# A change to a kernel

A Trainium2 kernel in raw Bass. Each change is traced through the code before it is run; then its result is given, and at the end why.

## The inputs

From the reference program:

~~~python
D_MODEL = 2048
BATCH = 1
SEQ = 256
DEPTH = 2
DEC_BATCH = 8
DEC_SEQ = 16
PAST_LEN = 128
CHUNK = 64
N_EVEN = (DEPTH + 1) // 2
N_ODD = DEPTH // 2
EPS = 1e-6
A_HEADS = 4
A_WIDTH = D_MODEL
A_HEAD_DIM = A_WIDTH // A_HEADS
GMLP_CHUNK = 128
B_HEADS = 8
B_DK = D_MODEL // B_HEADS
B_DV = D_MODEL // B_HEADS
B_WIDTH = B_HEADS * B_DV
ROPE_BASE = 10000.0
C_HEADS = 8
C_DK = D_MODEL // C_HEADS
C_DV = 2 * C_DK
C_WIDTH = C_HEADS * C_DV
GLA_RANK = 16
GLA_GATE_NORM = 16.0
GLA_BLOCK = 16
E_SPLITS = [A_WIDTH, A_WIDTH, A_WIDTH, B_HEADS * B_DK, B_HEADS * B_DK, B_WIDTH, B_WIDTH]
E_IN = sum(E_SPLITS)
E_MIX = A_WIDTH + B_WIDTH
O_SPLITS = [C_HEADS * C_DK, C_HEADS * C_DK, C_WIDTH, C_WIDTH, GLA_RANK]
O_IN = sum(O_SPLITS)
O_MIX = C_WIDTH
kernel_name = 'streaming_gmlp_retnet_gla_adaln'
_drawn_inputs = setup_inputs
def setup_inputs(seed: int = 0) -> dict:
    key = jax.random.key(seed)
    ks = jax.random.split(key, 24)
    f32 = jnp.float32
    nrm = lambda k, shape, s: jax.random.normal(k, shape, f32) * s
    return {
        'x_prompt': nrm(ks[0], (BATCH, SEQ, D_MODEL), 1.0),
        'x_sample': nrm(ks[1], (DEC_BATCH, DEC_SEQ, D_MODEL), 1.0),
        'state_ret': nrm(ks[2], (N_EVEN, DEC_BATCH, B_HEADS, B_DK, B_DV), B_DK ** -0.5),
        'state_gla': nrm(ks[3], (N_ODD, DEC_BATCH, C_HEADS, C_DK, C_DV), C_DK ** -0.5),
        'c_prompt': nrm(ks[4], (BATCH, D_MODEL), 1.0),
        'c_sample': nrm(ks[5], (DEC_BATCH, D_MODEL), 1.0),
        'norm_g': 1.0 + nrm(ks[6], (DEPTH, D_MODEL), 0.02),
        'w_mod': nrm(ks[7], (DEPTH, D_MODEL, 3 * D_MODEL), D_MODEL ** -0.5),
        'b_mod': nrm(ks[8], (DEPTH, 3 * D_MODEL), 0.02),
        'w_in_e': nrm(ks[9], (N_EVEN, D_MODEL, E_IN), D_MODEL ** -0.5),
        'gmlp_ln_g': 1.0 + nrm(ks[10], (N_EVEN, A_WIDTH), 0.02),
        'gmlp_ws': nrm(ks[11], (N_EVEN, A_HEADS, GMLP_CHUNK, GMLP_CHUNK), GMLP_CHUNK ** -0.5),
        'gmlp_bs': 1.0 + nrm(ks[12], (N_EVEN, A_HEADS, GMLP_CHUNK), 0.02),
        'ret_norm_g': 1.0 + nrm(ks[13], (N_EVEN, B_DV), 0.02),
        'w_out_e': nrm(ks[14], (N_EVEN, E_MIX, D_MODEL), E_MIX ** -0.5),
        'w_in_o': nrm(ks[15], (N_ODD, D_MODEL, O_IN), D_MODEL ** -0.5),
        'w_gk2': nrm(ks[16], (N_ODD, GLA_RANK, C_HEADS * C_DK), GLA_RANK ** -0.5),
        'b_gk': nrm(ks[17], (N_ODD, C_HEADS * C_DK), 0.02),
        'gla_norm_g': 1.0 + nrm(ks[18], (N_ODD, C_DV), 0.02),
        'w_out_o': nrm(ks[19], (N_ODD, O_MIX, D_MODEL), O_MIX ** -0.5),
        'final_g': 1.0 + nrm(ks[20], (D_MODEL,), 0.02),
    }
def setup_inputs(seed=0):
    import zlib
    import numpy as np
    out = dict(_drawn_inputs(seed))
    spreads = {}
    factors = {'gmlp_ln_g': 23.303,
     'gmlp_bs': 19.395,
     'ret_norm_g': 27.508,
     'b_gk': 4.852,
     'gla_norm_g': 100.645,
     'final_g': 23.025}
    for name, (base, spread) in spreads.items():
        noise = np.random.default_rng([zlib.crc32(name.encode()), seed]).standard_normal(out[name].shape)
        drawn = base * np.exp(spread * noise) if base else spread * noise
        out[name] = __import__('jax').numpy.asarray(drawn.astype(out[name].dtype))
    for name, factor in factors.items():
        out[name] = (out[name] * factor).astype(out[name].dtype)
    return out
~~~

## The kernel

This version passes the check below. Parts that the changes do not touch are left out, as marked.

~~~python
from contextlib import ExitStack
import numpy as np
import concourse.bass as bass
from concourse import mybir
from concourse.alu_op_type import AluOpType as ALU
F32 = mybir.dt.float32
F32R = mybir.dt.float32r
U8 = mybir.dt.uint8
ACT = mybir.ActivationFunctionType
P = 128
D = 2048
KT = D // P
NB = 8
LS = 16
NT = 3
NTOK = NT * P
SMP = 2 * P
W = 512
PAST = 128
A_HEADS, B_HEADS, C_HEADS = 4, 8, 8
DK = 256
DVB, DVC = 256, 512
KH = DK // P
RANK = 16
GATE = 1 / 16.0
# ... lines 26 to 30 left out
LEAD = 16
AHEAD = 3
N_GM = 128
R_RT, R_GL = N_GM // NSLOT, N_GM // NSLOT + 40
NBATCH = 4
# ... lines 36 to 40 left out
IN_HEAD = [[[], [8], [9, 10]], [[11], [12], [13]], [[16], [17], [18]], [[19], [20], [21]]]
IN_OUT = [[14, 15], [22, 23]]
BATCH = {}
for q in range(N_MOD):
    for b in range(NBATCH):
# ... lines 46 to 51 stand in the diff
A_GM, A_RT, A_GL = 0, 20, 44
Y_GM, Y_RT, Y_GL = 0, 16, 32
O_GM, O_RT, O_GL = 0, 8, 16
Z_RT, Z_GL = NT * A_HEADS, NT * (A_HEADS + B_HEADS)
YB = 8
NST = 4
CH_RT, CH_GL = 4, 8
N_RT = CH_RT * B_HEADS
HC_PW, HC_Q, HC_Q2, HC_K, HC_KE, HC_KO, HC_S = 0, 3, 6, 9, 11, 12, 13
def build(nc, a, consts, outs):
    y_p, y_s, ret_p, ret_s, gla_p, gla_s, gmlp_v = outs
    gate_dram = nc.dram_tensor("gate_rows", [2, NC9, D], F32, kind="Internal").ap()
# ... lines 64 to 70 left out
    with ExitStack() as ctx:
# ... lines 72 to 77 left out
        acc = bank("acc", [P, NT, W])
        T = [bank("turn0", [P, W]), bank("turn1", [P, W])]
        SC = bank("scores", [P, W])
        OB = [bank("mixed0", [P, W]), bank("mixed1", [P, W])]
# ... lines 82 to 101 left out
        def carve(at, *shape):
            v = work[:, at:at + int(np.prod(shape))]
            if len(shape) == 2:
                v = v.rearrange("p (a b) -> p a b", a=shape[0])
            if len(shape) == 3:
                v = v.rearrange("p (a b c) -> p a b c", a=shape[0], b=shape[1])
            return v
# ... lines 109 to 135 left out
        vb, wb = carve(5776, NT, DVB), carve(6544, NT, DVB)
        onb = carve(7312, NT, DVB)
# ... lines 138 to 157 left out
        wc = [carve(7444, W), carve(7956, W), carve(3348, W)]
        sTc = carve(8468, W)
        flat = [t[:, :, :].rearrange("p a b -> p (a b)")[:, 0:KT * RANK].rearrange("p (k c) -> p k c", k=KT) for t in yT]
        wlr = flat
# ... lines 162 to 167 stand in the diff
            xT_full h_prompt h_done hT_hi_done hT_done
            ln_in wcur_done va_done va_out mix_full mix_done z_tanh y_done yb_full yb_hi yb_lo g_in x_added
# ... lines 170 to 176 stand in the diff
        main_in = [sem(f"main_in{k}") for k in range(NSLOT)]
        mod_in = [sem(f"mod_in{k}") for k in range(len(MT))]
        st_in = [sem(f"st_in{i}") for i in range(NST)]
        st_out = [sem(f"st_out{i}") for i in range(NST)]
        def at_least(eng, sm, n):
            if not isinstance(n, int) or n > 0:
                eng.wait_ge(sm, n)
        def acc_ready(eng, t, ai, r, j=3):
# ... lines 185 to 214 left out
        def walk(eng, e):
# ... lines 216 to 240 left out
            def out_panel(kind, ph, pn, before, edge=False):
                kb, r, ai, yi, oi = {
# ... lines 243 to 281 left out
        def _(sp):
            def load(r, j, src):
                if isinstance(r, int) and r == R_RT:
                    sp.wait_ge(s["lo_ready"], N_GM - 3 + (2, 0, 3, 1)[j])
                else:
                    sp.wait_ge(s["lo_ready"], 4 * r + (j - 3))
                if not isinstance(r, int):
# ... lines 289 to 293 left out
                    sp.dma_start(dst, part).then_inc(raw_in[j], 16)
            def load_main(n, src):
                if n in (8, 9):
                    sp.wait_ge(s["mod_used"], max(nb for nb in range(8 * NBATCH) if SLOT[nb] == 0) + 1)
# ... lines 298 to 303 stand in the diff
                at_least(sp, s["mod_used"], LAST[nb] + 1)
                if nb == 3:
                    sp.wait_ge(s["cT_full"], 1)
                for i in range(2):
                    k = 4 * b + 2 * i
                    sp.dma_start(MT[SLOT[nb]][i], w_m[layer][:, k:k + GK, p * W:p * W + W])\
                        .then_inc(mod_in[SLOT[nb]], 16)
# ... lines 311 to 320 left out
            def modulation():
                for m in range(8):
                    for b in range(NBATCH):
# ... lines 324 to 326 left out
                            gmlp_main(0, 0, 0, m - 2)
                        load_batch(m, b)
            def gmlp(h, n0, ai, before):
# ... lines 330 to 344 stand in the diff
                    return v[:, :, :, bass.ds(h * DK, DK)]
                return src
            def ret(h, r, ai, oi, before, mid):
# ... lines 348 to 352 left out
            def gla(h, r, ai, oi, before, mid, first):
# ... lines 354 to 363 left out
            def finish():
                for t in range(NT):
                    dst = y_s.rearrange("b l d -> (b l) d") if t == 2 else y_p[0, P * t:P * t + P, :]
                    for c in range(2):
                        sp.wait_ge(s["final_done"], 2 * t + c + 1)
                        sp.dma_start(dst[:, D // 2 * c:D // 2 * c + D // 2], x[:, t, D // 2 * c:D // 2 * c + D // 2])\
                            .then_inc(s["y_out"], 16)
                sp.wait_ge(s["y_out"], 32 * NT)
                sp.wait_ge(s["va_out"], 16 * A_HEADS)
                sp.wait_ge(s["gate_out"], 16 * len(GATES))
                sp.wait_ge(s["pst_out"], 16 * (B_HEADS + C_HEADS))
                for i in range(NST):
                    sp.wait_ge(st_out[i], 16 * (B_HEADS + 2 * C_HEADS))
# ... lines 377 to 379 left out
        def _(pool):
            def start():
# ... lines 382 to 385 left out
                pool.drain()
# ... lines 387 to 405 left out
            def rsqrt(n, t0=0, t1=NT):
                pool.wait_ge(s["ms_done"], n)
                pool.tensor_tensor(rstd[:, t0:t1], ms[:, t0:t1], neg_half[:, t0:t1], ALU.pow).then_inc(s["rstd_done"], 1)
# ... lines 409 to 430 left out
            def products(ai, y, gate_tile):
                for t in range(NT):
                    pool.wait_ge(acc_out[t], ai + LEAD)
                    pool.tensor_tensor(y[:, t, :], y[:, t, :], gate_tile(t), ALU.mult).then_inc(s["y_done"], 1)
            def gmlp(h, n0, ai, before):
                at_least(pool, s["va_done"], h * NT + LEAD)
                if h == 0:
                    pool.wait_ge(s["mod_used"], 8 * NBATCH)
                pool.dma_start(ln_g, a["gmlp_ln_g"][0, h * W:h * W + W].partition_broadcast(P)).then_inc(s["ln_in"], 16)
# ... lines 440 to 446 left out
                for q in IN_HEAD[h][1]:
                    gate_store(q)
                pool.wait_ge(s["mix_done"], h * NT + NT + LEAD)
                products(ai + 3, ug, lambda t: wz[:, t, :])
                for q in IN_HEAD[h][2]:
                    gate_store(q)
            def gm_out(ph, pn, n, ai, yi, oi, before):
                out("gm", pn, ph * 8, None, ai, yi, oi, False, before)
                if pn == 2:
# ... lines 456 to 483 stand in the diff
                for dst, src in ((cs, consts["cos"]), (sn, consts["sin"]), (mask01, consts["mask01"]),
                                 (hc_all, consts["hc"]), (ret_g, a["ret_norm_g"][0].partition_broadcast(P))):
                    pool.dma_start(dst, src).then_inc(s["rt_const"], 16)
                gate_store(IN_OUT[1][1])
                pool.wait_ge(s["gate_out"], 16 * len(GATES))
                for dst, src in ((smask, consts["scan_mask"]), (parity, consts["parity"]),
                                 (gla_g, a["gla_norm_g"][0].partition_broadcast(P))):
                    pool.dma_start(dst, src).then_inc(s["gl_const"], 16)
                pool.dma_start(wlr_raw, w_o[:, :, 12288:12288 + RANK]).then_inc(s["lrw_in"], 16)
            def ret_piece(st, h, c):
# ... lines 494 to 506 left out
            def st_store(piece, dst, h, c, sc, n):
                pool.wait_ge(s["up_done"], sc * 2 + 2)
                apart(pool)
                pool.dma_start(piece(dst, h, c), state[c % NST][:, :].rearrange("p (b v) -> p b v", b=n))\
                    .then_inc(st_out[c % NST], 16)
            def spread_q(q_samples):
                for b2 in range(2):
                    qv = q_samples.rearrange("p k (b c l) -> p k b c l", c=2, l=LS)[:, :, :, b2, :]
                    dst = qmask[:, :, :, :].rearrange("p k (b c) l -> p k b c l", c=2)[:, :, :, b2, LS * b2:LS * b2 + LS]
                    for kt in range(KH):
                        last = pool.tensor_copy(dst[:, kt], qv[:, kt])
                last.then_inc(s["qm_done"], 1)
            def ret(h, r, ai, oi, before, mid):
                for c in range(CH_RT):
                    st_load(ret_piece, st_r, h, c, 4)
# ... lines 522 to 525 left out
                apart(pool)
                spread_q(qkT[:, 0:KH, SMP:NTOK])
                pool.wait_ge(s["pst_done"], h + 1)
                apart(pool)
# ... lines 530 to 548 stand in the diff
            def gate_weights(h):
                pool.dma_start(gkw[0:RANK, :], a["w_gk2"][0, :, bass.ds(h * DK, DK)]).then_inc(s["gkw_in"], 16)
                pool.dma_start(gkw[RANK:RANK + 1, :], a["b_gk"][:, bass.ds(h * DK, DK)]).then_inc(s["gkw_in"], 16)
            def gla(h, r, ai, oi, before, mid, first):
                for c in range(NST):
                    st_load(gla_piece, st_g, h, c, 2)
                if first:
                    rsqrt(2 + A_HEADS + B_HEADS, 0, 2)
# ... lines 557 to 571 left out
                pool.wait_ge(s["dec_done"], h * 5 + 1)
                apart(pool)
                spread_q(qd[:, :, SMP:NTOK])
                if not (isinstance(h, int) and h == C_HEADS - 1):
                    pool.wait_ge(s["gk_full"], h * KH + KH + LEAD)
                    apart(pool)
                    gate_weights(h + 1)
                pool.wait_ge(s["pst_done"], h * KH + (B_HEADS + KH))
                apart(pool)
# ... lines 581 to 594 stand in the diff
            def finish():
                for t in range(NT):
                    rsqrt(4 + A_HEADS + B_HEADS + C_HEADS + t, t, t + 1)
            walk(pool, dict(start=start, modulation=modulation, gmlp=gmlp, gm_out=gm_out, ret_setup=ret_setup, ret=ret, gla=gla,
                          out=out, finish=finish))
        @block.scalar
        def _(act):
            def split(r, j):
                jj, rr = (j + AHEAD) % NSLOT, r + (j + AHEAD) // NSLOT
                act.wait_ge(raw_in[jj], 32 * rr + (32 - 32 * R_RT))
                act.wait_ge(s["w_used"], 4 * r + j + LEAD)
                act.activation(whi[jj][:, :, :], raw[jj][:, :, :], ACT.Copy).then_inc(s["hi_ready"], 1)
# ... lines 607 to 609 left out
            def split_main(n):
                if n >= N_GM:
                    act.wait_ge(raw_in[n - N_GM], 32)
# ... lines 613 to 623 left out
            def panel_out(q):
                act.wait_ge(s["mod_used"], BATCH[q, NBATCH - 1] + 1)
# ... lines 626 to 667 left out
            def turned(before, q0, wide=False):
                kind, h, yi, yb = before
                for q in (q0, q0 + 1):
                    src = turn_bank(kind, q, wide)[:, 0:NTOK].rearrange("p (o n) -> p o n", o=1)
                    act.wait_ge(s["yb_full"], yi + (q + 1))
                    act.activation(yT[0][:, bass.ds(yb + q, 1), :],
                                   src, ACT.Copy, scale=0.5).then_inc(s["yb_hi"], 1)
            def ret_state(before):
                act.wait_ge(s["o_full"], before[1] * 2 + 1)
                act.activation(onb[:, 0:2, :], OB[0][:, :].rearrange("p (t v) -> p t v", t=2), ACT.Copy)\
                   .then_inc(s["rp_done"], 1)
# ... lines 679 to 681 left out
            def gmlp(h, n0, ai, before):
                for p in range(3):
# ... lines 684 to 690 left out
                    for t in range(NT):
                        acc_ready(act, t, ai + p, 0, n + 7)
                        if p == 2:
                            act.activation(wz[:, t, :], acc[:, t, :], ACT.Tanh, scale=0.5).then_inc(s["z_tanh"], 1)
# ... lines 695 to 700 left out
            def gm_out(ph, pn, n, ai, yi, oi, before):
                for g in range(4):
                    split_main(n + g + 3)
                    if g == 1 and before:
                        turned(before, 0, True)
                        turned(before, 2, True)
                        act.wait_ge(s["va_out"], before[1] * 16 + 16)
                if pn % 2:
                    panel_out(IN_OUT[ph][pn // 2])
            def out(kind, pn, kb, r, ai, yi, oi, edge, before, behind=False):
                split(r, 0)
                if edge and kind == "gl":
                    return
                if behind:
# ... lines 715 to 724 stand in the diff
                    act.wait_ge(s["pst_out"], before[1] * 16 + 16)
                split(r, 3)
            def ret(h, r, ai, oi, before, mid):
                split(r, 0)
# ... lines 729 to 734 left out
                for t in range(NT):
                    acc_ready(act, t, ai, r + 1)
                    act.activation(qkr[:, t, :], acc[:, t, :], ACT.Copy).then_inc(acc_out[t], 1)
# ... lines 738 to 745 left out
                if before:
                    act.wait_ge(s["pst_out"], before[1] * 16 + 16)
# ... lines 748 to 756 left out
                for t in range(NT):
# ... lines 758 to 760 left out
                    act.activation(vb[:, t, :], acc[:, t, 0:DVB], ACT.Copy).then_inc(s["v_done"], 1)
                    act.activation(wb[:, t, :], acc[:, t, DVB:W], ACT.Tanh, scale=0.5).then_inc(s["z_tanh"], 1)
            def gla(h, r, ai, oi, before, mid, first):
                def gates():
# ... lines 765 to 767 left out
                    act.drain()
                    act.activation(ee, ee, ACT.Exp, scale=-1.0)
                    act.drain()
# ... lines 771 to 785 left out
                for t in range(NT):
                    acc_ready(act, t, ai, r + 1)
                    act.activation(vc[:, t, :], acc[:, t, :], ACT.Copy).then_inc(acc_out[t], 1)
                if first:
                    gates()
                def factors():
                    act.wait_ge(s["dif_done"], h * 2 + 1)
                    for sign, dst in ((GATE, qd), (-GATE, kd)):
                        act.activation(dst[:, :, 0:SMP], ee[:, :, 0:SMP], ACT.Exp, scale=sign)
                        last = act.activation(dst[:, :, SMP:NTOK], bb[:, :, SMP:NTOK], ACT.Exp, scale=sign)
# ... lines 796 to 856 left out
            def gate_high(h):
                act.wait_ge(s["gkw_in"], h * 32 + 32)
                for p in (0, 32):
                    last = act.activation(gk3[p:p + RANK + 1, :], gkw[0:RANK + 1, :], ACT.Copy)
                last.then_inc(s["gkw_hi"], 1)
            def first_tiles(r):
# ... lines 863 to 886 left out
                for p in (0, 64):
                    last = act.activation(lr3[p:p + RANK, :], OB[0][0:RANK, 0:NTOK], ACT.Copy)
# ... lines 889 to 891 left out
            def level_exp(n):
                w = 64 << n
                v = lev[n % 2].rearrange("p k (n w) -> p k n w", w=w)
                for kt in range(KH):
                    act.activation(v[:, kt, :, 0:w // 2], v[:, kt, :, 0:w // 2], ACT.Exp, scale=-GATE)
                    last = act.activation(v[:, kt, :, w // 2:w], v[:, kt, :, w // 2:w], ACT.Exp, scale=GATE)
# ... lines 898 to 901 left out
        def _(dve):
            def split(r, j):
                jj, rr = (j + AHEAD) % NSLOT, r + (j + AHEAD) // NSLOT
                dve.wait_ge(s["hi_ready"], 4 * rr + (jj + 1))
                dve.tensor_tensor(wlo[jj][:, :, :], raw[jj][:, :, :], whi[jj][:, :, :].bitcast(F32),
                                  ALU.subtract).then_inc(s["lo_ready"], 1)
# ... lines 908 to 963 left out
            def diagonals(t0=0, t1=NT):
                for t in range(t0, t1):
                    last = dve.tensor_scalar(diag[:, t, :], ident[:, :], rstd[:, t:t + 1], None, ALU.mult)
# ... lines 967 to 980 left out
            def selected(q, src):
# ... lines 982 to 989 left out
                last = dve.tensor_tensor(m, src[:, 0:4 * NC9].rearrange("p (c n) -> p c n", c=4),
                                         vec(48 * layer + 4 * p), ALU.add)
                if p >= 4:
                    dve.drain()
                    last = dve.scalar_tensor_tensor(out=m, in0=m, scalar=1.0, in1=vec(96 + KT * layer + 4 * (p - 4)),
# ... lines 995 to 1020 left out
            def turned(before, q0, wide=False):
                kind, h, yi, yb = before
                for q in (q0, q0 + 1):
                    src = turn_bank(kind, q, wide)[:, 0:NTOK].rearrange("p (o n) -> p o n", o=1)
                    dve.wait_ge(s["yb_hi"], yi + (q + 1))
                    dve.scalar_tensor_tensor(out=yT[1][:, bass.ds(yb + q, 1), :],
                                             in0=src, scalar=0.5,
                                             in1=yT[0][:, bass.ds(yb + q, 1), :].bitcast(F32),
                                             op0=ALU.mult, op1=ALU.subtract).then_inc(s["yb_lo"], 1)
            def silu(z0, th, z, t0=0, t1=NT):
                for t in range(t0, t1):
                    dve.wait_ge(s["z_tanh"], z0 + (t + 1))
                    dve.scalar_tensor_tensor(out=th(t), in0=th(t), scalar=1.0, in1=z(t),
                                             op0=ALU.add, op1=ALU.mult).then_inc(acc_out[t], 1)
            def gmlp(h, n0, ai, before):
                dve.wait_ge(s["wsT_done"], 2)
                dve.drain()
# ... lines 1038 to 1046 left out
                def normalise():
# ... lines 1048 to 1051 left out
                    dve.drain()
                def weigh():
                    dve.wait_ge(s["ln_in"], h * 16 + 16)
                    for t in range(NT):
                        dve.tensor_tensor(va[:, t, :], va[:, t, :], ln_g, ALU.mult).then_inc(s["va_done"], 1)
                def mixed():
                    for t in range(NT):
                        dve.wait_ge(s["mix_full"], h * NT + (t + 1) + LEAD)
                        dve.wait_ge(acc_out[t], ai + 2 + LEAD)
                        dve.scalar_tensor_tensor(out=ug[:, t, :], in0=(OB[0], OB[1], SC)[t][:, :],
                                                 scalar=bs_cur[:, t // 2:t // 2 + 1], in1=ug[:, t, :],
                                                 op0=ALU.add, op1=ALU.mult).then_inc(s["mix_done"], 1)
                for p in range(3):
# ... lines 1065 to 1079 left out
                    if p == 2:
                        silu(h * NT, lambda t: wz[:, t, :], lambda t: acc[:, t, :])
                    split_main(n + 10)
            def gm_out(ph, pn, n, ai, yi, oi, before):
                for g in range(4):
                    split_main(n + g + 3)
                    if g == 0 and pn == 0:
                        selected(IN_HEAD[2 * ph + 1][2][0], SC)
                    if g == 0 and pn == 2:
                        selected(IN_OUT[ph][0], T[0])
                    if g == 1 and before:
                        turned(before, 0, True)
                        turned(before, 2, True)
# ... lines 1093 to 1110 stand in the diff
                    dve.tensor_tensor(out_tmp[kind][:, t, :], acc[:, t, :], out_g[g_kind or kind][:, t // 2, :], ALU.mult)\
                       .then_inc(acc_out[t], 1)
            def out(kind, pn, kb, r, ai, yi, oi, edge, before, behind=False):
                split(r, 0)
                if not behind and kind != "gm" and not (isinstance(pn, int) and pn == 0):
                    dve.drain()
                    dve.wait_ge(s["x_added"], oi * NT + LEAD)
                    apart(dve)
                    x_stats(pn - 1)
                if behind:
                    before = None
                if edge:
                    for t in range(2):
                        edge_tile(kind, t, ai, oi, r)
                        if kind == "gl":
                            tile_norm(t, t + 1, 3 + A_HEADS + B_HEADS + C_HEADS + t + 1)
                            dve.wait_ge(s["fg_in"], 16)
# ... lines 1128 to 1133 left out
                    edge_tile(kind, 2, ai, oi, r)
                    if kind == "rt":
                        tile_norm(2, 3, 3 + A_HEADS + B_HEADS, lambda: split(r, 3))
                        diagonals(2, 3)
                    return
                if True:
                    if kind == "rt" and before:
                        ret_norm(before)
                        dve.drain()
                        for t in range(NT):
# ... lines 1144 to 1156 stand in the diff
                    ret_update(before, 2)
                    ret_update(before, 3)
            def ret_update(before, c):
                for i in range(2):
                    dve.wait_ge(s["up_full"], before[1] * (2 * CH_RT) + (2 * c + i + 1))
                    half = state[c][:, W * i:W * i + W]
                    dve.scalar_tensor_tensor(out=half, in0=half, scalar=hc[:, HC_S:HC_S + 1], in1=ret_up_bank(c, i)[:, :],
                                             op0=ALU.mult, op1=ALU.add).then_inc(s["up_done"], 1)
            def ret_norm(before):
                h = before[1]
                dve.wait_ge(s["rp_done"], h + 1)
# ... lines 1168 to 1172 left out
                dve.drain()
                for t in range(NT):
                    dve.scalar_tensor_tensor(out=onb[:, t, :], in0=o_tile(t), scalar=fac[:, t:t + 1], in1=ret_g,
                                             op0=ALU.mult, op1=ALU.mult).then_inc(s["o_done"], 1)
# ... lines 1177 to 1180 left out
            def ret(h, r, ai, oi, before, mid):
# ... lines 1182 to 1199 left out
                dve.drain()
                dve.tensor_copy(hc, hc_all[:, bass.ds(h, 1), :].rearrange("p o c -> p (o c)"))
                for t in range(NT):
                    dve.drain()
# ... lines 1204 to 1209 left out
                    dve.drain()
                    v4 = qkr[:, t, :].rearrange("p (q n) -> p q n", q=4)
                    dve.tensor_tensor(v4, v4, cs[:, t:t + 1, :].to_broadcast([P, 4, P]), ALU.mult)
                    dve.drain()
# ... lines 1214 to 1236 left out
                for n, (c0, c1) in enumerate(((0, 256), (256, 384), (384, 512))):
                    last = dve.scalar_tensor_tensor(out=sTb[:, c0:c1], in0=SC[:, c0:c1],
# ... lines 1239 to 1242 left out
            def first_tiles(r):
                for p in (0, 32, 64):
                    last = dve.tensor_copy(lr3[p:p + 32, :], ident[p:p + 32, (RANK, 0, 64 + RANK)[p // 32]:(RANK, 0, 64 + RANK)[p // 32] + 1].to_broadcast([32, NTOK]))
# ... lines 1246 to 1270 left out
            def level_diff(n):
# ... lines 1272 to 1274 left out
                for kt in range(KH):
                    last = dve.tensor_tensor(v[:, kt], b[:, kt],
# ... lines 1277 to 1279 left out
            def level_mult(n):
# ... lines 1281 to 1284 left out
                for kt in range(KH):
                    dve.tensor_tensor(v[:, kt, :, 0:w // 2], v[:, kt, :, 0:w // 2], k[:, kt, :, 0:w // 2], ALU.mult)
                    last = dve.tensor_tensor(v[:, kt, :, w // 2:w], v[:, kt, :, w // 2:w], q[:, kt, :, w // 2:w],
                                             ALU.mult)
                last.then_inc(s["dec_done"], 1)
            def gla(h, r, ai, oi, before, mid, first):
# ... lines 1291 to 1303 left out
                for kt in range(KH):
                    dve.scalar_tensor_tensor(out=ee[:, kt, :], in0=OB[kt][:, 0:NTOK], scalar=0.0, in1=ee[:, kt, :],
                                             op0=ALU.min, op1=ALU.subtract).then_inc(s["gk_done"], 1)
                dve.drain()
                for kt in range(KH):
                    dve.tensor_tensor_scan(bb[:, kt, :], smask, ee[:, kt, :], 0.0, ALU.mult, ALU.add)
                dve.drain()
                dve.tensor_scalar(bend, bb[:, :, SMP - 1], GATE, None, ALU.mult)
                dve.wait_ge(s["pst_out"], h * 16 + 16 * B_HEADS)
# ... lines 1313 to 1318 left out
                for kt in range(KH):
                    dve.tensor_tensor(e16[:, kt], b16[:, kt], b16[:, kt, :, LS - 1:LS].to_broadcast([P, NB, LS]),
                                      ALU.subtract)
                    last = dve.tensor_tensor(e32[:, kt], b32[:, kt], b32[:, kt, :, 15:16].to_broadcast([P, 8, 32]),
                                             ALU.subtract)
                last.then_inc(s["dif_done"], 1)
# ... lines 1325 to 1332 left out
                dve.wait_ge(s["exp_done"], h * 5 + 4)
                dve.tensor_tensor(qd, qd, qkTc[:, 0:KH, :], ALU.mult)
                dve.tensor_tensor(kd, kd, qkTc[:, KH:2 * KH, :], ALU.mult).then_inc(s["dec_done"], 1)
                level_mult(0)
                level_mult(1)
                dve.tensor_tensor(ee, ee, qkTc[:, KH:2 * KH, :], ALU.mult).then_inc(s["dec_done"], 1)
                split(r + 2, 2)
                split(r + 2, 3)
                dve.wait_ge(s["lev_used"], h + 1)
                level_diff(2).then_inc(s["dif_done"], 1)
                split(r + 3, 0)
                dve.wait_ge(s["exp_done"], h * 5 + 5)
# ... lines 1345 to 1352 left out
                def sample_norm(between):
                    dve.wait_ge(s["o_full"], h * 2 + (2 * B_HEADS + 2))
                    dve.bn_stats(stats[:, 2, 0, :], SC[:, :])
                    norm(1, None, h + (3 + A_HEADS + B_HEADS), between=between)
                    for t in range(NT):
                        dve.scalar_tensor_tensor(out=onc[:, t, :], in0=onc[:, t, :] if t < 2 else SC[:, :],
                                                 scalar=rstd[:, t:t + 1],
                                                 in1=gla_g, op0=ALU.mult, op1=ALU.mult).then_inc(s["o_done"], 1)
                def update(c):
                    for i in range(2):
                        b = gla_sample(c, i)
                        dve.wait_ge(s["up_full"], h * (2 * CH_GL) + (2 * N_RT + 2 * c + i + 1))
                        half = state[c % NST][:, W * i:W * i + W]
                        dve.scalar_tensor_tensor(out=half, in0=half, scalar=eb[:, c // 4, b:b + 1],
                                                 in1=up_bank(c, i)[:, :], op0=ALU.mult, op1=ALU.add)\
                           .then_inc(s["up_done"], 1)
# ... lines 1369 to 1378 stand in the diff
                    update(c)
                    update(c + 1)
                    if c == CH_GL - 2:
                        silu(h * NT + Z_GL, lambda t: wc[t], lambda t: acc[:, t, :])
                    split(r + 4 + c // NSLOT, c % NSLOT + 1)
                    if c == 2:
                        dve.wait_ge(s["op_done"], h * 2 + 2)
                        for t in range(2):
                            dve.bn_stats(stats[:, t, 0, :], onc[:, t, :])
                sample_norm(None)
            def final(t, c):
                part = x[:, t, D // 2 * c:D // 2 * c + D // 2]
                dve.scalar_tensor_tensor(out=part, in0=part, scalar=rstd[:, t:t + 1],
                                         in1=fin_g[:, D // 2 * c:D // 2 * c + D // 2],
                                         op0=ALU.mult, op1=ALU.mult).then_inc(s["final_done"], 1)
# ... lines 1394 to 1400 left out
        def _(pe):
# ... lines 1402 to 1528 left out
            def turned(before):
                kind, h, yi, yb = before
                pe.wait_ge(s["yb_lo"], yi + (2 if kind == "rt" else 4))
# ... lines 1532 to 1536 left out
            def gmlp(h, n0, ai, before):
                def mix():
                    pe.wait_ge(s["va_done"], h * NT + NT + LEAD)
                    pe.wait_ge(s["sel_done"], IN_HEAD[h][1][0] + 1)
# ... lines 1541 to 1563 left out
            def gm_out(ph, pn, n, ai, yi, oi, before):
                for g in range(NSLOT):
# ... lines 1566 to 1577 left out
                    if g % 2:
                        if g == 1 and pn == 0:
                            pe.wait_ge(s["sel_done"], IN_HEAD[2 * ph + 1][2][0] + 1)
                        batch(IN_OUT[ph][pn // 2], 2 * (pn % 2) + g // 2)
            def out(kind, pn, kb, r, ai, yi, oi, edge, before, behind=False):
# ... lines 1583 to 1585 left out
                for g in range(NSLOT):
                    granule(4 * r + g, g, yT, GK * g, g == 0, g == NSLOT - 1, ai)
                    if before and behind:
                        if g == 2:
                            turned(before)
                    elif before and kind == "rt":
# ... lines 1592 to 1594 left out
                            ret_round(before, 0)
                        if g == 2:
                            turn_out(before, 0, True)
                            turned(before)
# ... lines 1599 to 1608 stand in the diff
            def ret_setup():
                select(N_MOD - 1, SC)
                pe.wait_ge(s["sel_done"], N_MOD)
            def ret_prompt(before):
# ... lines 1613 to 1615 left out
                pe.wait_ge(s["o_done"], h * NT + LEAD)
# ... lines 1617 to 1637 left out
            def ret_round(before, c):
                h, kt = before[1], c // 2
                if c:
                    pe.wait_ge(s["up_done"], h * (2 * CH_RT) + 2 * c)
                else:
                    pe.wait_ge(s["rp_done"], h + 1)
# ... lines 1644 to 1842 left out
def shape_constants():
# ... lines 1844 to 1847 left out
    turned = [f(ang.astype(np.float64)).astype(f32).reshape(NT, P, P).transpose(1, 0, 2) for f in (np.cos, np.sin)]
# ... lines 1849 to 1884 left out
def kernel(**inputs):
# ... lines 1886 to 1892 left out
        return nc.dram_tensor(name, array.shape, mybir.dt.from_np(array.dtype), kind="ExternalInput").ap()
    args = {n: dram_in(f"in_{n}", inputs[n]) for n in _INS}
    consts = {n: dram_in(f"const_{n}", v) for n, v in shape_constants().items()}
    outs = [nc.dram_tensor(f"out_{i}", s, F32, kind="ExternalOutput").ap() for i, s in enumerate(_OUTS)]
# ... lines 1897 to 1899 left out
~~~

## The check

Each version is built for the chip and then run in the instruction-level simulator with its race detector on. The run must end, and the outputs must be finite and agree with the reference within bounds. A version can fail by a data race, a semaphore race, a deadlock, NaN or inf, wrong values, a read of memory that it has not written, or a refusal by the build. The simulator fills memory that was never written with NaN and refuses most reads of bytes that still belong to an earlier tile. The race detector takes semaphore waits and drains, with what follows from them, as order. Queue order serves between TensorE's matmuls and transposes, except in the row-tile case below; on another engine it does not order a compute instruction's write after an earlier compute instruction's read, whatever the distance. It also counts as data races, when nothing orders them, two engines on one PSUM bank and 32-partition quadrant, reads included; two matmuls from different row tiles of one tiling mode into one bank and quadrant; and two Pool instructions in which different Q7 cores both read or both write the same 16 partitions, the cores being counted from each operand's start partition. A wait on an engine's compute instruction covers its earlier compute instructions. Most reads of SBUF or PSUM bytes last written under another tensor's name are refused, padding included.

## Change 1, to the kernel above

~~~diff
--- before.py
+++ after.py
@@ -46,6 +46,15 @@
         BATCH[q, b] = NBATCH * q + b
         if q in (9, 10):
             BATCH[q, b] = NBATCH * 9 + 2 * b + q - 9
+BEHIND = {n: [] for n in range(N_GM)}
+for h in range(A_HEADS):
+    for p in range(3):
+        for q in IN_HEAD[h][p]:
+            for b in range(NBATCH):
+                BEHIND[(h // 2) * (N_GM // 2) + 24 * (h % 2) + 8 * p + 2 * b + 3].append((q, b))
+for ph in range(2):
+    for i in range(8):
+        BEHIND[min(ph * (N_GM // 2) + 48 + 2 * i + 3, N_GM - 1)].append((IN_OUT[ph][i // 4], i % 4))
 SLOT = [nb % 5 if nb < 8 * NBATCH else 1 + nb % 2 for nb in range(N_MOD * NBATCH)]
 TURN = [SLOT[:nb].count(SLOT[nb]) for nb in range(N_MOD * NBATCH)]
 LAST = [max([-1] + [n for n in range(nb) if SLOT[n] == SLOT[nb]]) for nb in range(N_MOD * NBATCH)]
@@ -162,6 +171,7 @@
         fin_g = carve(2580, D)
         out_tmp = {"gm": carve(5120, NT, W), "rt": carve(3216, NT, W), "gl": carve(276, NT, W)}
         out_g = {"gm": carve(6656, 2, W), "rt": carve(5776, 2, W), "last rt": carve(4752, 2, W), "gl": carve(7444, 2, W)}
+        edge_g = {"rt": carve(7312, 2, W), "gl": carve(5140, 2, W)}
         names = """passed hi_ready lo_ready w_used acc_full const_in ws_in bs_in x_in c_in ident_done
             cT_full th_done cT_done zero_done ws_zero ws_masked wsT_full wsT_done
             vrow_in vec_full vec_done gb_in gate_out mod_used modsb_done sel_full sel_done ms_done rstd_done diag_done
@@ -170,7 +180,7 @@
             rt_const rot_done qkT_full qkT_done sc_full sT_done kd_done qm_done v_done o_full o_done
             pst_full pst_done pst_out up_full up_done
             gl_const lrw_in lrw_hi lrw_done lrT_full ones_done lrT_hi lrT_done gkw_in gkw_hi gkw_done gk_full gk_ln
-            gk_done rp_done op_done dif_done exp_done dec_done lev_used kt_full kt_done fg_in final_done y_out""".split()
+            gk_done rp_done op_done dif_done exp_done dec_done lev_used kt_full kt_done edge_in fg_in final_done y_out""".split()
         s = {n: sem(n) for n in names}
         raw_in = [sem(f"raw_in{j}") for j in range(NSLOT)]
         acc_out = [sem(f"acc_out{t}") for t in range(NT)]
@@ -298,6 +308,8 @@
                 else:
                     at_least(sp, s["lo_ready"], n - 1 if n < 8 else n - 3)
                 sp.dma_start(main_raw(n), src).then_inc(main_in[main_slot(n)], 16)
+                for q, b in BEHIND[n]:
+                    load_batch(q, b)
             def load_batch(q, b):
                 layer, p = PANEL[q]
                 nb = BATCH[q, b]
@@ -330,15 +342,10 @@
                 for p in range(3):
                     for g in range(6 if h + p == 0 else 0, 8):
                         gmlp_main(h, n0, p, g)
-                        if g % 2:
-                            for q in IN_HEAD[h][p]:
-                                load_batch(q, g // 2)
             def gm_out(ph, pn, n, ai, yi, oi, before):
                 for g in range(4):
                     k = ph * 8 + GK * g
                     load_main(n + g, wo[0][:, k:k + GK, pn * W:pn * W + W])
-                    if g % 2:
-                        load_batch(IN_OUT[ph][pn // 2], 2 * (pn % 2) + g // 2)
             def two_projections(w, c0, gap, h):
                 def src(k):
                     v = w[:, k:k + GK, c0:c0 + 2 * gap].rearrange("p k (s n) -> p k s n", s=2)
@@ -456,28 +463,31 @@
                     gate_store(IN_OUT[ph][0])
             def out(kind, pn, kb, r, ai, yi, oi, edge, before, behind=False):
                 layer = int(kind == "gl")
-                def gate_rows(g):
+                def gate_rows(g, pn, landed):
                     pool.dma_start(g[:, 0, :], gate_dram[layer, 0, bass.ds(pn * W, W)].partition_broadcast(P))\
-                        .then_inc(s["g_in"], 16)
+                        .then_inc(landed, 16)
                     pool.dma_start(g[:, 1, :], gate_dram[layer, 1:NC9, bass.ds(pn * W, W)]
                                    .rearrange("b (o n) -> b o n", o=1).to_broadcast([NB, LS, W]))\
-                        .then_inc(s["g_in"], 16)
+                        .then_inc(landed, 16)
+                if edge:
+                    return
                 gates = 3 if kind == "gm" and pn == 0 else 4 if layer == 0 else 8
                 pool.wait_ge(s["gate_out"], 16 * gates)
                 pool.wait_ge(s["yb_full"], yi)
                 pool.wait_ge(acc_out[2], ai + LEAD)
                 apart(pool)
                 if not (kind == "rt" and before and not behind):
-                    gate_rows(out_g["last rt" if kind == "rt" and not behind else kind])
-                if edge and kind == "gl":
-                    pool.wait_ge(s["pst_out"], 16 * (B_HEADS + C_HEADS))
-                    pool.dma_start(fin_g, a["final_g"].partition_broadcast(P)).then_inc(s["fg_in"], 16)
-                if edge:
-                    return
+                    gate_rows(out_g["last rt" if kind == "rt" and not behind else kind], pn, s["g_in"])
                 for t in range(NT):
                     pool.wait_ge(acc_out[t], ai + 1 + LEAD)
                     xs = x[:, t, bass.ds(pn * W, W)]
                     pool.tensor_tensor(xs, xs, out_tmp[kind][:, t, :], ALU.add).then_inc(s["x_added"], 1)
+                if kind != "gm" and before and not behind:
+                    pool.wait_ge(s["up_done"], 2 * N_RT if kind == "rt" else 2 * (N_RT + CH_GL * C_HEADS))
+                    pool.wait_ge(s["pst_out"], 16 * (B_HEADS if kind == "rt" else B_HEADS + C_HEADS))
+                    gate_rows(edge_g[kind], 3, s["edge_in"])
+                    if kind == "gl":
+                        pool.dma_start(fin_g, a["final_g"].partition_broadcast(P)).then_inc(s["fg_in"], 16)
             def ret_setup():
                 pool.wait_ge(s["x_added"], NT * O_RT + LEAD)
                 pool.wait_ge(s["mix_done"], NT * A_HEADS + LEAD)
@@ -530,19 +540,16 @@
                 pool.dma_start(ret_p[0, 0, bass.ds(h, 1)].rearrange("o (k p) v -> p (o k) v", p=P), pst)\
                     .then_inc(s["pst_out"], 16)
                 rsqrt(h + (2 + A_HEADS))
-                for c in range(2):
-                    st_store(ret_piece, ret_s[0], h, c, h * CH_RT + c, 4)
                 if isinstance(h, int) and h == B_HEADS - 1:
-                    pass
-                else:
-                    pool.wait_ge(s["o_done"], h * NT + NT + LEAD)
-                    products(ai + 2, onb, lambda t: wb[:, t, :])
-                if isinstance(h, int) and h == B_HEADS - 1:
-                    pool.wait_ge(s["yb_full"], Y_RT + 2 * YB)
                     g = out_g["last rt"]
                     pool.dma_start(g[:, 0, :], gate_dram[0, 0, 0:W].partition_broadcast(P)).then_inc(s["g_in"], 16)
                     pool.dma_start(g[:, 1, :], gate_dram[0, 1:NC9, 0:W]
                                    .rearrange("b (o n) -> b o n", o=1).to_broadcast([NB, LS, W])).then_inc(s["g_in"], 16)
+                for c in range(2):
+                    st_store(ret_piece, ret_s[0], h, c, h * CH_RT + c, 4)
+                if not (isinstance(h, int) and h == B_HEADS - 1):
+                    pool.wait_ge(s["o_done"], h * NT + NT + LEAD)
+                    products(ai + 2, onb, lambda t: wb[:, t, :])
                 for c in range(2, CH_RT):
                     st_store(ret_piece, ret_s[0], h, c, h * CH_RT + c, 4)
                 st_free(h + 1)
@@ -581,14 +588,16 @@
                 pool.dma_start(gla_p[0, 0, bass.ds(h, 1)].rearrange("o (k p) v -> p (o k) v", p=P), pstc)\
                     .then_inc(s["pst_out"], 16)
                 for c in range(CH_GL):
+                    if c == CH_GL - 2 and isinstance(h, int) and h == C_HEADS - 1:
+                        rsqrt(h + (4 + A_HEADS + B_HEADS))
                     st_store(gla_piece, gla_s[0], h, c, h * CH_GL + (N_RT + c), 2)
                     if c in (1, 3):
                         for cc in (c - 1, c):
                             pool.wait_ge(st_out[cc], h * 32 + 16 * (B_HEADS + 1))
                             apart(pool)
                             st_load(gla_piece, st_g, h, cc + NST, 2)
-                rsqrt(h + (4 + A_HEADS + B_HEADS))
                 if not (isinstance(h, int) and h == C_HEADS - 1):
+                    rsqrt(h + (4 + A_HEADS + B_HEADS))
                     pool.wait_ge(s["o_done"], h * NT + (B_HEADS + 1) * NT + LEAD)
                     products(ai + 3, onc, lambda t: wc[t])
                 st_free(h * 2 + (B_HEADS + 2))
@@ -715,10 +724,10 @@
                     before = None
                 if kind == "rt" and before:
                     ret_state(before)
+                split(r, 1)
                 if kind != "rt" and before:
                     turned(before, 0, True)
                     turned(before, 2, True)
-                split(r, 1)
                 split(r, 2)
                 if kind == "rt" and before:
                     turned(before, 0, True)
@@ -1093,18 +1102,18 @@
                 panel_done("gm", ai, oi, 0, n + 3)
             def edge_tile(kind, t, ai, oi, r):
                 if t == 0:
-                    dve.wait_ge(s["g_in"], oi * 32 + 32)
+                    dve.wait_ge(s["edge_in"], 32 if kind == "rt" else 64)
                 acc_ready(dve, t, ai, r)
                 tmp, xs = out_tmp[kind][:, t, :], x[:, t, 3 * W:4 * W]
                 at_least(dve, s["x_added"], oi * NT + LEAD)
-                dve.tensor_tensor(tmp, acc[:, t, :], out_g[kind if kind == "gl" else "last rt"][:, t // 2, :], ALU.mult)\
+                dve.tensor_tensor(tmp, acc[:, t, :], edge_g[kind][:, t // 2, :], ALU.mult)\
                    .then_inc(acc_out[t], 1)
                 dve.drain()
                 dve.tensor_tensor(xs, xs, tmp, ALU.add).then_inc(s["x_added"], 1)
                 dve.drain()
                 dve.bn_stats(stats[:, t, 3, :], xs)
             def panel_done(kind, ai, oi, r, j, g_kind=None):
-                dve.wait_ge(s["g_in"], oi * 32 + 32)
+                dve.wait_ge(s["g_in"], oi * 32 + (0 if kind == "gl" else 32))
                 for t in range(NT):
                     acc_ready(dve, t, ai, r, j)
                     at_least(dve, s["x_added"], oi * NT + (t - 2) + LEAD)
@@ -1144,13 +1153,12 @@
                             dve.tensor_tensor(onb[:, t, :], onb[:, t, :], wb[:, t, :], ALU.mult).then_inc(s["y_done"], 1)
                         ret_update(before, 0)
                         ret_update(before, 1)
+                    split(r, 1)
+                    if before:
+                        turned(before, 0, True)
                     if kind != "rt" and before:
-                        turned(before, 0, True)
                         turned(before, 2, True)
-                    split(r, 1)
                     split(r, 2)
-                    if kind == "rt" and before:
-                        turned(before, 0, True)
                     split(r, 3)
                 panel_done(kind, ai, oi, r, 3, None if behind or kind != "rt" else "last rt")
                 if kind == "rt" and before:
@@ -1369,10 +1377,12 @@
                 for c in range(0, CH_GL, 2):
                     split(r + 4 + c // NSLOT, c % NSLOT)
                     if ends and c == CH_GL - 2:
-                        sample_norm(lambda: (update(c), update(c + 1)))
+                        def gated(t0, t1):
+                            silu(h * NT + Z_GL, lambda t: wc[t], lambda t: acc[:, t, :], t0, t1)
+                        sample_norm(lambda: (update(c), update(c + 1), gated(0, 2)))
+                        gated(2, 3)
+                        dve.drain()
                         for t in range(NT):
-                            silu(h * NT + Z_GL, lambda t: wc[t], lambda t: acc[:, t, :], t, t + 1)
-                            dve.drain()
                             dve.tensor_tensor(onc[:, t, :], onc[:, t, :], wc[t], ALU.mult).then_inc(s["y_done"], 1)
                         split(r + 4 + c // NSLOT, c % NSLOT + 1)
                         return
@@ -1599,10 +1609,9 @@
                         if g == 3:
                             ret_round(before, 2)
                     elif before:
-                        if g == 0:
+                        if g == 1:
                             turn_out(before, 0, True)
                             turn_out(before, 2, True)
-                        if g == 1:
                             pe.wait_ge(s["yb_lo"], before[2] + 2)
                         if g == 2:
                             turned(before)
~~~

### Trace

1. The diff in order.
- BEHIND: table from main granule n to modulation batches (q, b).
- edge_g: "rt" at columns 7312..8336, "gl" at 5140..6164. New semaphore edge_in.
- SP: load_batch is issued from load_main through BEHIND; the calls in gmlp and gm_out go.
- Pool out: edge returns early; edge gates and fin_g load during the last group's first panel.
- Pool ret: "last rt" gates (4752..5776) load before the stores, without the yb_full wait.
- Pool gla: last head's rsqrt precedes store 6.
- ACT and DVE out: split(r,1) precedes the turns; DVE's rt turn precedes split(r,2).
- DVE edge_tile and panel_done: edge_in, edge_g, new g_in count.
- DVE gla: the SiLU of tiles 0 and 1 moves into sample_norm's `between`; products come after.
- PE out: gl turns move from g 0 to g 1.

2. Is batch order kept? Before, batch b followed main granule base+2b+1; now it follows base+2b+3. Panel 8 (h 0, p 1): n = 11, 13, 15, 17. Panels 9 and 10: n = 19, 21, 23, 25, each list [(9,b),(10,b)], matching BATCH = 36+2b+(q-9). Head 1 starts at 27 and ends at 49. IN_OUT phase 0: 51..65; head 2 starts at 67. Phase 1: i=6 gives 127, and i=7 gives 129, clipped to 127, appended after i=6. The order is monotone and nothing is lost; indices stay within N_GM. load_batch is defined later in the same function but called after definition. Order holds, so SLOT, TURN and LAST still fit.

3. Can a later batch load deadlock SP against PE? IN_OUT phase 0, i=0: PE takes it after granule 49; SP issues it after main 51, which waits lo_ready >= 48. Granule 49 itself needs 50 low parts, so that wait has passed. At the end, i=7 follows main 127, lo_ready >= 124, while PE consumes it after granule 127. For buffers, batch nb waits for nb-2, consumed several granules before any main that SP is withholding (main 52 in the first case). No cycle. Batch 32 uses slot 1 and waits for batch 31, as LAST says.

4. Does g_in still count? Panels oi 0..14 add 32 each, 480; panel 15 is rt's edge and adds none. gl's first panel, oi 16, brings the total to 512, and DVE waits oi*32+0 = 512. A middle one, oi 20: 20 panels by then, 640 = 20*32. Panel 30 waits 960 = 30*32. Panel 31 is the edge. The rt panels before 15 keep +32. edge_in gets 32 from rt's pair, then 32 from gl's; the waits are 32 and 64. gl's pair is issued only after later x_added values, which follow DVE's wait for 32, so no other increment can meet it.

5. Is edge_g "rt" free when written? It covers onb (7312..8080) and 256 further columns. Pool's out issues it after `pool.wait_ge(acc_out[t], ai + 1 + LEAD)` for three t. Those increments come from panel_done, after DVE's `turned(before, 0, True)`, which waits yb_hi, which waits yb_full from PE's last transposes of onb. So all readers of onb are done. Columns 8080..8336 have occupants on lines left out; the code adds waits on up_done 64 and pst_out 128, every update and prompt store. The other live tiles, out_tmp 3216..4752 and "last rt" 4752..5776, are disjoint.

6. Can those waits hang Pool? up_done 64 comes from DVE's ret_update(2) and (3) after panel 0's panel_done. Pool's earlier st_store for c 2, 3 already waited for the same 64. DVE's panel 0 needs x_added only to oi*NT+0, from before. It closes.

7. For gl: the wait 2*(32+64) = 192 is every update and pst_out 256 every store. It sits under `before and not behind`; which phases set that is on lines of walk left out. Pool hands the y products to DVE only for the last head, consistent with one such panel. edge_g "gl" 5140..6164 avoids out_tmp 276..1812, fin_g 2580..4628 and out_g 7444..8468. fin_g covers wc[2] (3348..3860), last read by DVE's product before panel 0.

8. Does the SiLU move expose wc? Before, mult t=0,1 preceded the silu that increments acc_out[2]. Now `gated(2,3)` increments acc_out[2] before any product reads wc[0] (7444) and wc[1] (7956). Pool's gate_rows writes out_g "gl" = 7444..8468 after acc_out[2]. Is there another wait? `pool.wait_ge(s["yb_full"], yi)`. The value of yi is on lines left out; that it is waited bare even for gm phase 0, and that ret used `Y_RT + 2 * YB` before the last rt gates, points to the count after the phase, 64 for the last. Transposes of the last head's onc wait for y_done of the products, so yb_full 64 covers both reads. This closes on that reading of yi.

9. Is "last rt" free without the yb_full wait? Pool has passed pst_done for head 7 and rsqrt, whose ms_done follows ret_norm's wait for o_full, so the output matmuls are finished. The rounds 2 and 3 ran after the old wait point as well, so their inputs could not be in 4752..5776. The carve lines are left out; nothing printed overlaps it (vb begins at 5776). The earlier load adds to g_in only after panel 11 was consumed.

10. Reordered gla: DVE raises ms_done before `between`; Pool's rsqrt now sits ahead of store 6, which needs update(6). Stores 0..5 need updates already made. z_tanh comes from ACT, and non-last heads wait for it before sample_norm too. After gated(2,3) comes dve.drain(), so the products see wc and onc.

11. Turns for gl: PE runs granules 0 and 1, then the transposes, then waits yb_lo +2 before granule 2 (blocks 4, 5), +4 before granule 3. ACT and DVE split(r,1) wait granule 0 only; split(r,2) waits granule 1. For rt, PE transposes after granule 2, whose weights come from split(r-1,3); granule 3 uses split(r,0). DVE's turned before split(r,2) waits on ACT, which waits on that granule. No cycle.

12. Nothing printed fails. The riskiest new access is the Pool DMA into out_g "gl" over wc[0] and wc[1], closed by the yb_full wait; next are the edge tiles over unseen carves, covered by up_done and pst_out. The forecast is a pass, with some doubt left by hidden lines.

Verdict before the run: it passes the check (chance of passing: 75 in 100).

### Result

The version passed the check. It also gave the right result on a Trainium2 chip.

## Why change 1 passed

A near version deadlocked:

~~~text
DeadlockException: Deadlock detected!
simulate(): machine quiescent with 41 timeline(s) still parked — deadlock:
  core 0 I-1737: parked on SemWait { wait: SyncWait { sync_type: semaphore, id: 102, ant_name: Some("lo_ready"), wait_mode: sem_ge_reg, wait_value: None, wait_reg: Some("SP_tmp_1676") }, receive_overhead_ns: 0 }
  core 0 I-18188: parked on SemWait { wait: SyncWait { sync_type: semaphore, id: 195, ant_name: Some("acc_out0"), wait_mode: sem_ge_reg, wait_value: None, wait_reg: Some("PE_tmp_18185") }, receive_overhead_ns: 29 }
~~~

From that version to this one:

~~~diff
--- before.py
+++ after.py
@@ -1114,5 +1114,5 @@
                 dve.bn_stats(stats[:, t, 3, :], xs)
             def panel_done(kind, ai, oi, r, j, g_kind=None):
-                dve.wait_ge(s["g_in"], oi * 32 + 32)
+                dve.wait_ge(s["g_in"], oi * 32 + (0 if kind == "gl" else 32))
                 for t in range(NT):
                     acc_ready(dve, t, ai, r, j)
~~~

The place most easily broken is the count on `g_in`. Every panel used to add 32 to it. The change sends the rt edge panel's two gate DMAs to `edge_in`, and `out` now has `if edge: return`, so panel 15 adds nothing.

From the code, panels 0 to 14 leave 480 and the first gl panel's pair makes 512 when `panel_done` runs with oi = 16. The changed wait, `oi * 32 + (0 if kind == "gl" else 32)`, asks for exactly 512. The rt panels before the edge still need and get +32. On the edges, `edge_in` waits for 32 and then 64, matching one pair per kind.

The near version differs in that single line: it waited for 16 * 32 + 32 = 544. The missing 32 could come only from panel 17's gates. Pool issues those after `pool.wait_ge(acc_out[2], ai + LEAD)`, and the increments of `acc_out` come from the `panel_done` that is parked.

The message prints PE parked on `acc_out0` and SP on `lo_ready`, both register-valued waits. They are likely downstream of the stalled DVE, whose own wait is not among the entries printed. The rule, that a wait must be reachable by the increments that can precede it, comes from the code. The changed version's pass in the simulator and its right result on the chip are both reported.

The trace in hindsight. Step 4 decided it: it recounted 480, 512 and 16 * 32 = 512, and these recount correctly, as do 640 at panel 20 and 960 at panel 30. That is the very line on which the near version deadlocked.

Step 3 is false in "batch nb waits for nb-2" for one further batch: batch 33 has slot 2, whose last user is batch 27, so it waits on 27. The step named only batch 32 as the exception. Step 9 is false in "nothing printed overlaps it": `out_tmp["gm"]` (5120..6656) and `edge_g["gl"]` (5140..6164) both overlap 4752..5776. The overlap does no harm, because the gm panels are over before the retention heads and the gl edge pair is loaded only after the last gl head's stores.

Step 7 (when `before and not behind` holds), step 8 (the value of yi), and step 9 (occupants of 4752..5776 and where `ms_done` is raised) rested on left-out lines. The pass settles them for the race detector in the runs made, though it does not print the values.

To carry over. When a change moves one panel's DMA increments to another semaphore, recount every later absolute wait on the old one, and check whether the missing increments could only be issued after that wait.
